# A change to a kernel

A Trainium2 kernel in raw Bass. Each change is traced through the code before it is run; then its result is given, and at the end why.

## The inputs

From the reference program:

~~~python
D_MODEL = 1024
BATCH = 1
SEQ = 512
DEPTH = 2
CHUNK = 64
N_META = 16
Q_BLOCK = 128
N_MIXERS = 3
NEG_INF = -1e30
REL_BUCKETS = 32
REL_MAX_DIST = 128
REL_HEADS = 16
D_FF = 2816
A_HEADS = 8
A_HD = 64
A_VD = 2 * A_HD
B_HEADS = 16
B_Q_RANK = 256
B_KV_RANK = 256
B_VD = 64
IDX_HEADS = 8
IDX_DIM = 64
TOPK_MAX = 256
C_Q_HEADS = 16
C_KV_HEADS = 2
C_GROUP = C_Q_HEADS // C_KV_HEADS
C_HD = 64
WINDOW = 128
WINDOW_CHUNKS = -(-WINDOW // CHUNK)
C_BEHIND = WINDOW_CHUNKS * CHUNK
DEPTH_2 = 1
HEAD_DIM = 64
ATTN_PATTERNS = ((128, 1), (512, 4), (2048, 16))
N_PATTERNS = 3
HEADS_PER_PATTERN = 4
N_ATTN_HEADS = N_PATTERNS * HEADS_PER_PATTERN
ATTN_WIDTH = N_ATTN_HEADS * HEAD_DIM
ATTN_OUT_WIDTH = HEADS_PER_PATTERN * HEAD_DIM
N_KEYS = ATTN_PATTERNS[0][0] // ATTN_PATTERNS[0][1] + 1
REL_MAX_DIST_2 = 2048
SSM_GROUP = 16
SSM_STATE = 64
SSM_WIDTH = 512
SSM_GROUPS = SSM_WIDTH // SSM_GROUP
DT_MIN = 1e-3
DT_MAX = 1e-1
MEM_LEN = 256
XATTN_HEADS = 4
XATTN_HEAD_DIM = 128
def setup_inputs(seed=0):
    out = dict(first_inputs(seed))
    for name, value in second_inputs(seed + 1).items():
        if name != "x":
            out[name + "_2"] = value
    return out
def setup_inputs(seed=0):
    import zlib
    import numpy as np
    out = dict(_drawn_inputs(seed))
    spreads = {}
    factors = {'a_lambda': 3.415,
     'b_q_norm': 8.0,
     'ffn1_norm_2': 8.0,
     'mix_norm_2': 8.0,
     'ssm_a_re_2': 64.0,
     'ssm_a_im_2': 35.472,
     'ssm_log_dt_2': 41.12,
     'ssm_b_re_2': 52.808,
     'ssm_b_im_2': 50.616,
     'ssm_c_re_2': 51.896,
     'ssm_c_im_2': 50.04,
     'mem_norm_2': 8.0,
     'ffn2_norm_2': 24.288,
     'final_norm_2': 7.944,
     'rel_table_2': 3.618}
    for name, (base, spread) in spreads.items():
        noise = np.random.default_rng([zlib.crc32(name.encode()), seed]).standard_normal(out[name].shape)
        drawn = base * np.exp(spread * noise) if base else spread * noise
        out[name] = __import__('jax').numpy.asarray(drawn.astype(out[name].dtype))
    for name, factor in factors.items():
        out[name] = (out[name] * factor).astype(out[name].dtype)
    return out
~~~

## The kernel

This version passes the check below. Parts that the changes do not touch are left out, as marked.

~~~python
import math
from contextlib import ExitStack
import numpy as np
import concourse.bass as bass
from concourse import mybir
F32 = mybir.dt.float32
F32R = mybir.dt.float32r
I32 = mybir.dt.int32
ALU = mybir.AluOpType
ACT = mybir.ActivationFunctionType
AX = mybir.AxisListType
P = 128
D = 1024
KC = D // P
META = 16
SEQ = 512
TOK = META + SEQ
CHUNK = 64
F_FF = 2816
FC = F_FF // P
HEADS = 16
BUCKETS = 32
QT = SEQ // P
A_HEADS = 8
B_HEADS = 16
# ... lines 26 to 40 left out
DIL_LEN = D0 + 2 * D1
FFN_SEMS = (
    "w0 w1 f0 f1 f2 f3 f4 f5 rounded split x_hi x_lo squared sq_on summed rooted up_mm up_free up_gate "
# ... lines 44 to 50 stand in the diff
        "summed h_var rooted qk_on v_turn v_nat scored logits expd weighed turned pt_there "
        "pv_mm o_sq o_sum o_root o_on m_scored m_logits m_expd m_weighed m_turned m_pt m_pv m_sq m_sum m_root "
        "m_on oh ol_p ol_d hm lm added"),
    "fb_": FFN_SEMS,
    "b_": (
        "c_bw uq0 uq1 uq2 uv_there"),
    "bl_": (
        "there_g there_i there_cq there_kv there_q sq_a sq_d summed rooted normed idx_mm cq_mm kv_mm took "
        "gained kidx_sum q_sums kv_sum kidx_root q_mean q_root kv_root weighed kidx_on ckv_on qidx_mm"),
    "l_": (
        "q_mm q_ev squared added_sq ssq_mm i_mm relued i_added v_mm v_ev u_mean u_root scored logits expd "
        "weights turned pt_ready pv_mm mixed wo0 wo1 o_mm o_added"),
    "fd_": FFN_SEMS,
    "t_": "loaded",
    "s_": (
        "c_in w0 w1 w2 w3 rounded split x_hi x_lo sq_a summed rooted normed chunk_mm u_ready b_wid c_wid b_turned "
# ... lines 67 to 80 left out
def build(nc, x_t, meta_t, mem_t, bias_onehot, dil_onehot, rel_bias, dil_table, gains, wi, wo, w_out,
          a_qkv, a_lambda, a_qk_gain, a_subln, b_in, b_idx, b_uq, b_qidx, b_uv, b_gains,
          s_u, s_a, s_b, s_c, s_d, d_qkv, x_qkv, gate_w, merge_w, out):
    top = ExitStack()
    with top:
        def sb(ctx, name, shape, dt=F32):
            return ctx.enter_context(nc.sbuf_tensor(name, shape, dt))
        armed = {}
        def arm(pool, *tags):
            for tag in tags:
                hold = ExitStack()
                armed[tag] = hold, [hold.enter_context(nc.semaphore(tag + n)) for n in STAGE_SEMS[tag].split()]
                for s in armed[tag][1]:
                    pool.sem_clear(s)
                for s in armed[tag][1]:
                    pool.sem_inc(s, 1)
        def sems(ctx, tag):
            hold, got = armed.pop(tag)
            ctx.callback(hold.close)
            return got
        with nc.Block() as block:
            @block.gpsimd
            def _(pool):
                arm(pool, "c_")
        acc = top.enter_context(nc.psum_tensor("acc", [P, 8, 512], F32))
        h = sb(top, "h", [P, KC, TOK])
        ident = sb(top, "ident", [P, P])
        ones = sb(top, "ones", [P, P])
        ones64 = sb(top, "ones64", [P, P])
        gain = sb(top, "gain", [P, 11, KC])
        eps_t = sb(top, "eps_t", [P, 1])
        EARLY_COLS = 4 * P
        first_w = sb(top, "first_w", [P, EARLY_COLS])
# ... lines 114 to 116 left out
        near_rows = nc.dram_tensor("near_rows", (SLOTS, P, D0), F32, kind="Internal").ap()
        wide_rows = nc.dram_tensor("wide_rows", (2, SLOTS, P, D1), F32, kind="Internal").ap()
# ... lines 119 to 124 stand in the diff
        def fetch_first(sp, layer):
            sp.dma_start(first_w[:, :], wi[layer, 0][:, 0:EARLY_COLS]).then_inc(first_there, 16)
# ... lines 127 to 129 left out
        turns_stored = top.enter_context(nc.semaphore("turns_stored"))
        gates_stored = [top.enter_context(nc.semaphore(f"gates_stored{n}")) for n in range(GATES_HELD)]
        opening = ExitStack()
        held = [sb(opening, "fa_xh", [P, KC, TOK], F32R), sb(opening, "fa_xl", [P, KC, TOK], F32R),
                sb(opening, "fa_raw", [P, 4, KC * P]), sb(opening, "fa_wh", [P, 4, KC * P], F32R),
                sb(opening, "fa_wl", [P, 4, KC * P], F32R)]
# ... lines 136 to 142 stand in the diff
            d_onehot = sb(st, "d_onehot", [BUCKETS + 1, DIL_LEN])
# ... lines 144 to 150 stand in the diff
            with nc.Block() as block:
                @block.sync
# ... lines 153 to 170 stand in the diff
                            act.wait_ge(part_there[k // 2], 17)
                        act.activation(held[0][:, k, :], h[:, k, :], ACT.Copy, scale=gain[:, 0, k:k + 1]).then_inc(x_hi, 1)
                    act.wait_ge(first_there, 16)
                    act.activation(held[3][:, 0, 0:EARLY_COLS], first_w[:, :], ACT.Copy).then_inc(w_hi, 1)
                @block.gpsimd
                def _(pool):
                    pool.memset(ones[:, :], 1.0)
                    pool.memset(eps_t[:, :], EPS)
                    pool.memset(ident[:, :], 0.0).then_inc(zeroed, 1)
                    pool.wait_ge(zeroed, 2)
# ... lines 181 to 184 left out
                def _(dve):
# ... lines 186 to 189 left out
                    dve.memset(d_table[BUCKETS:BUCKETS + 1, :], MASKED).then_inc(filled, 1)
                    def take_bias(n):
                        a, w = cuts_b[n]
                        dve.wait_ge(vec_mm, 1 + n + 1)
                        dve.tensor_copy(bias_v[:, a:a + w], acc[0:HEADS, n, 0:w]).then_inc(vec_ev, 1)
                    def take_dil(n):
                        a, w = cuts_d[n]
                        dve.wait_ge(vec_mm, 1 + len(cuts_b) + n + 1)
                        dve.tensor_copy(dil_v[:, a:a + w], acc[0:12, len(cuts_b) + n, 0:w]).then_inc(vec_ev, 1)
                    def rest_of_x(k):
                        dve.wait_ge(x_hi, 1 + k + 1)
                        dve.scalar_tensor_tensor(held[1][:, k, :], h[:, k, :], gain[:, 0, k:k + 1],
# ... lines 202 to 223 stand in the diff
        def replicate_heads(sp, n):
            if n == 0:
# ... lines 226 to 235 left out
        onward_there = [top.enter_context(nc.semaphore(f"onward_there{n}")) for n in range(2)]
# ... lines 237 to 241 left out
        def ffn_stage(tag, at, n, parts, following, beside=(), ahead=None, held=None, onward=None, store=None, scratch=None):
            pieces = split_tokens(n)
# ... lines 244 to 250 left out
            last_part = len(parts) - 1
            with ExitStack() as st:
# ... lines 253 to 263 left out
                if not scratch:
                    scratch = sb(st, tag + "scratch", [P, 6, n])
                sq = scratch[:, 0:2, :]
                ssum, rstd, gate, prod = (scratch[:, 2 + k, :] for k in range(4))
                silu = gate
                made = X_AHEAD if store else 0
                (w0, w1, f0, f1, f2, f3, f4, f5, rounded, split, x_hi, x_lo, squared, sq_on, summed, rooted, up_mm,
                 up_free, up_gate, up_silu, up_prod, g_hi, g_lo, dn_mm, dn_h) = sems(st, tag)
                landed = [w0, w1]
                first_landed = [[f0, f1, f2, f3], [f4, f5]]
# ... lines 274 to 288 left out
                with nc.Block() as block:
                    @block.sync
                    def _(sp):
                        if store:
# ... lines 293 to 299 stand in the diff
                            ahead.load(sp)
                        for p, (layer, g) in enumerate(parts):
                            more = beside if p == 0 else ()
                            if p:
                                for b in range(2):
                                    sp.wait_ge(split, loads_done(p, b - 2))
                                    sp.dma_start(raw[:, b, :], wi[layer, b]).then_inc(landed[b], 16)
                            for part in more:
                                n_ = part[0]
                                sp.wait_ge(split, piece_done(n_, FIRST[n_] - 1) if n_ < 2 else loads_done(0, n_))
                                sp.dma_start(raw[:, n_ % 2, :], wi[layer, n_ + 2]).then_inc(landed[n_ % 2], 16)
                                for copy, which in part[1:]:
                                    copy(sp, which)
                            if p == 0 and not more:
                                for b in range(2):
                                    sp.wait_ge(split, piece_done(b, FIRST[b] - 1))
                                    sp.dma_start(raw[:, b, :], wi[layer, b + 2]).then_inc(landed[b], 16)
# ... lines 317 to 327 left out
                        if onward:
                            for b in range(2):
                                sp.wait_ge(split, loads_done(last_part, FC + 2 * KC - 2 + b))
# ... lines 331 to 415 left out
                    def _(act):
# ... lines 417 to 419 left out
                        def round_piece(b, j):
                            if (b, j) == (0, 0):
                                act.wait_ge(first_there, 16 * len(fetched))
                            else:
                                act.wait_ge(first_landed[b][j], 17)
                            act.activation(wh[:, b, piece(b, j)], piece_of_raw(b, j), ACT.Copy).then_inc(rounded, 1)
                        def round_x(p, k):
                            act.activation(xh[:, k, :], h[:, k, at:at + n], ACT.Copy,
                                           scale=gain[:, parts[p][1], k:k + 1]).then_inc(x_hi, 1)
                        def square(p, k):
                            if p or k >= 2:
                                act.wait_ge(sq_on, 1 + (KC - 1) * p + max(k - 2, min(k // 2, 1)))
                            act.activation(sq[:, k % 2, :], h[:, k, at:at + n], ACT.Square).then_inc(squared, 1)
                        def root(p):
                            act.wait_ge(summed, 1 + p + 1)
                            act.activation(folded(rstd[:, :], n), acc[:, up_base(p, 1) + 2:up_base(p, 1) + 2 + np_, 0:wide],
                                           ACT.Sqrt, scale=1.0 / D, bias=eps_t[:, :]).then_inc(rooted, 1)
                        def chunk(p, i, b, size):
# ... lines 438 to 441 left out
                            act.activation(silu[:, :], gate[:, :], ACT.Silu).then_inc(up_silu, 1)
# ... lines 443 to 445 left out
                        def round_onward_x(k):
                            act.activation(xh[:, k, :], h[:, k, at:at + n], ACT.Copy,
                                           scale=gain[:, onward.gain, k:k + 1]).then_inc(x_hi, 1)
# ... lines 449 to 451 left out
                            act.activation(wh[:, 0, j * KC * P:(j + 1) * KC * P], raw[:, 0, j * KC * P:(j + 1) * KC * P],
                                           ACT.Copy).then_inc(rounded, 1)
# ... lines 454 to 459 stand in the diff
                            for k in range(1, 4):
                                round_x(0, k)
                        for k in range(4, 6):
                            round_x(0, k)
                        round_piece(0, 1)
                        for k in range(6, KC):
                            round_x(0, k)
                        round_piece(0, 2)
                        round_piece(0, 3)
                        if store:
# ... lines 470 to 476 left out
                        for p in range(len(parts)):
# ... lines 478 to 483 left out
                            for c in range(KC):
                                for b in range(2):
# ... lines 486 to 488 left out
                                    elif p < last_part and b == 0:
                                        act.wait_ge(dn_mm, 1 + 2 * KC * p + 2 * c + b + 1)
                                        round_weights(b, UP, slot_landed(p + 1, 0))
                                    elif p == last_part and onward and b == 0:
                                        act.wait_ge(dn_mm, 1 + 2 * KC * p + 2 * c + b + 1)
                                        for j in range(2):
                                            round_onward_weights(j)
                                if p < last_part:
# ... lines 497 to 502 stand in the diff
                                    if c < KC - 1:
                                        square(p + 1, c)
                                elif c < KC - 1:
                                    act.wait_ge(dn_h, 1 + 1 + KC * p + c + 1)
                                    square(p + 1, c)
                            if p < last_part:
                                round_weights(1, UP, slot_landed(p + 1, 0))
                    @block.vector
                    def _(dve):
# ... lines 512 to 519 left out
                        def rest_of_x(p, k):
                            dve.wait_ge(x_hi, 1 + KC * p + k + 1)
                            dve.scalar_tensor_tensor(xl[:, k, :], h[:, k, at:at + n], gain[:, parts[p][1], k:k + 1],
                                                     xh[:, k, :].bitcast(F32), ALU.mult,
                                                     ALU.subtract).then_inc(x_lo, 1)
# ... lines 525 to 552 left out
                        def rest_of_onward_x(k):
                            dve.wait_ge(x_hi, 1 + KC * len(parts) + k + 1)
# ... lines 555 to 557 left out
                        def rest_of_onward_weights(j):
                            dve.wait_ge(rounded, loads_done(last_part, FC + 2 * KC - 1) + j + 1)
                            cols = slice(j * KC * P, (j + 1) * KC * P)
                            dve.tensor_tensor(wl[:, 0, cols], raw[:, 0, cols], wh[:, 0, cols].bitcast(F32),
                                              ALU.subtract).then_inc(split, 1)
                        dve.sem_inc(dn_h, 1)
# ... lines 564 to 569 stand in the diff
                            for k in range(1, 4):
                                rest_of_x(0, k)
                        for k in range(4, 6):
                            rest_of_x(0, k)
                        split_piece(0, 1)
                        for k in range(6, KC):
                            rest_of_x(0, k)
# ... lines 577 to 637 left out
        def diff_stage(held):
# ... lines 639 to 642 left out
            with ExitStack() as st:
# ... lines 644 to 648 left out
                sq = sb(st, "a_sq", [P, 2, TOK])
# ... lines 650 to 676 left out
                (c_in, c_bw, c_dot, c_exp, w0, w1, w2, w3, rounded, split, sq_a, nsum, varied, tok_mm, tok_root, tok_on, proj_mm,
                 ev_q, ev_v, summed, h_var, rooted, qk_on, v_turn, v_nat, scored, logits, expd, weighed,
                 turned, pt_there, pv_mm, o_sq, o_sum, o_root, o_on, m_scored, m_logits, m_expd, m_weighed, m_turned,
                 m_pt, m_pv, m_sq, m_sum, m_root, m_on, oh, ol_p, ol_d, hm, lm, added) = sems(st, "a_")
                there = [w0, w1, w2, w3]
                pieces = split_tokens(TOK)
# ... lines 683 to 690 left out
                def made(c):
# ... lines 692 to 700 left out
                with nc.Block() as block:
                    @block.sync
                    def _(sp):
# ... lines 704 to 717 left out
                        for c in range(RING + MADE, NW):
                            sp.wait_ge(split, made(c - RING))
# ... lines 720 to 722 left out
                    def _(pool):
                        def split_weights(c):
                            pool.wait_ge(rounded, made(c))
# ... lines 726 to 737 left out
                    def _(pe):
# ... lines 739 to 747 left out
                        def projected(n, s, halves=(0, 1)):
                            c = 3 * n + s
                            if c >= MADE:
                                pe.wait_ge(split, made(c))
# ... lines 752 to 755 left out
                        def sums(n):
                            pe.wait_ge(ev_q, 1 + 2 * n + 2)
                            if n == 0:
                                pe.wait_ge(tok_root, 2)
                            if n >= 2:
                                pe.wait_ge(o_sq, 1 + n - 1)
                                pe.wait_ge(o_root, 1 + n - 1)
                            for s in range(2):
                                pe.matmul(acc[:, N_BANK + s, :], ones64[:, :], sq[:, s, META:], start=True, stop=True)
                            pe.matmul(acc[:, O_BANK, 256:256 + 2 * META], ones64[:, :], sq[:, :, 0:META],
                                      start=True, stop=True).then_inc(summed, 1)
# ... lines 767 to 942 left out
                    def _(act):
# ... lines 944 to 1057 left out
                        act.activation(om[:, 1, :], acc[:, 0, 0:P], ACT.Sqrt, scale=1.0 / P,
                                       bias=eps_t[:, :]).then_inc(m_root, 1)
# ... lines 1060 to 1070 left out
                    def _(dve):
                        def logit(n, t):
# ... lines 1073 to 1089 left out
                            else:
                                dve.drain()
                                dve.sem_inc(logits, 1)
# ... lines 1093 to 1144 left out
                        dve.reciprocal(rtok[0:META, QT:QT + 1], rtok[0:META, QT:QT + 1]).then_inc(tok_on, 1)
# ... lines 1146 to 1224 left out
        def dsa_stage():
            with ExitStack() as st:
                mix = sb(st, "b_mix", [P, KC, SEQ])
                bw = sb(st, "b_bw", [P, HEADS, TOK])
                ckv = sb(st, "b_ckv", [P, 2, TOK])
# ... lines 1230 to 1232 left out
                g_lat = sb(st, "b_g_lat", [P, 3, 2])
# ... lines 1234 to 1237 left out
                c_bw, uq0, uq1, uq2, uv_there = sems(st, "b_")
# ... lines 1239 to 1243 left out
        def latents(st, ckv, g_lat, widx, eps_q, uv, bw, c_bw, early, uq_there, uv_there):
# ... lines 1245 to 1251 left out
            sq = sb(st, "b_sq", [P, 5, TOK])
            rk = sb(st, "b_rk", [P, TOK])
            rkv = sb(st, "b_rkv", [P, TOK])
            mean_q = sb(st, "b_mean_q", [P, QT])
            s_q = sb(st, "b_s_q", [P, QT])
            qidx, kidx, _, _, _, qn, w_uq = early_parts(early)
            (there_g, there_i, there_cq, there_kv, there_q, sq_a, sq_d, summed, rooted, normed, idx_mm, cq_mm,
             kv_mm, took, gained, kidx_sum, q_sums, kv_sum, kidx_root, q_mean, q_root, kv_root, weighed, kidx_on, ckv_on,
             qidx_mm) = sems(st, "bl_")
            pieces = split_tokens(TOK)
# ... lines 1262 to 1265 left out
            QIDX_BANK = (5, 2, 3, 0)
            with nc.Block() as block:
                @block.sync
                def _(sp):
                    sp.dma_start(w_i[:, :], b_idx).then_inc(there_i, 16)
                    sp.dma_start(g_lat[:, :, :], b_gains).then_inc(there_g, 16)
# ... lines 1272 to 1274 left out
                    sp.dma_start(uv[:, :, :], b_uv.rearrange("h p n -> p h n")).then_inc(uv_there, 16)
# ... lines 1276 to 1279 left out
                def _(pe):
# ... lines 1281 to 1297 left out
                    def latent(c, bank):
                        for b, (a, n) in enumerate(pieces):
# ... lines 1300 to 1305 left out
                    pe.wait_ge(took, 1 + 2)
                    for b, (a, n) in enumerate(pieces):
                        last = pe.matmul(acc[0:64, 2 + b, 0:n], ones[0:64, 0:64], sq[0:64, 4, a:a + n],
                                         start=True, stop=True)
                    last.then_inc(kidx_sum, 1)
# ... lines 1311 to 1316 stand in the diff
                        for c in range(2):
                            last = pe.matmul(acc[:, 4, i:i + 1], sq[:, c, i * P:(i + 1) * P], ones[:, 0:1],
                                             start=c == 0, stop=c == 1)
                    last.then_inc(q_sums, 1)
                    def index_queries(c):
                        for k in range(2):
                            last = pe.matmul(acc[:, QIDX_BANK[c], :], wq_v[:, k, c * P:(c + 1) * P], qn[:, k, :],
                                             start=k == 0, stop=k == 1)
                        last.then_inc(qidx_mm, 1)
                    pe.wait_ge(there_q, 17)
                    index_queries(0)
# ... lines 1328 to 1339 stand in the diff
                    act.activation(nsq[:, 0, :], h[:, KC - 1, :], ACT.Square).then_inc(sq_a, 1)
                    act.wait_ge(summed, 2)
                    act.activation(folded(rstd[:, :], TOK), acc[:, 6:6 + np_, 0:wide], ACT.Sqrt,
                                   scale=1.0 / D, bias=eps_t[:, :]).then_inc(rooted, 1)
                    act.wait_ge(idx_mm, 2)
                    act.activation(folded(kx[0:72, :], TOK), acc[0:72, 2:2 + np_, 0:wide], ACT.Copy).then_inc(took, 1)
                    act.activation(folded(sq[0:64, 4, :], TOK), acc[0:64, 2:2 + np_, 0:wide],
                                   ACT.Square).then_inc(took, 1)
                    act.wait_ge(gained, 2)
                    for c in range(2):
                        act.wait_ge(cq_mm, 1 + c + 1)
                        act.activation(qn[:, c, :], acc[:, 4 + c, :], ACT.Copy, scale=g_lat[:, 0, c:c + 1]
                                       ).then_inc(took, 1)
                        act.activation(sq[:, c, 0:SEQ], acc[:, 4 + c, :], ACT.Square).then_inc(took, 1)
                    act.wait_ge(kidx_sum, 2)
                    act.activation(folded(rk[0:64, :], TOK), acc[0:64, 2:2 + np_, 0:wide], ACT.Sqrt,
                                   scale=1.0 / 64, bias=eps_t[0:64, :]).then_inc(kidx_root, 1)
                    for c, bank in enumerate((6, 0)):
                        act.wait_ge(kv_mm, 1 + c + 1)
# ... lines 1359 to 1374 stand in the diff
                    dve.reciprocal(rstd[:, :], rstd[:, :])
                    dve.drain()
# ... lines 1377 to 1380 left out
                    dve.tensor_scalar(g_lat[:, 2, :], g_lat[:, 2, :], RANK ** -0.5, None, ALU.mult).then_inc(gained, 1)
                    dve.wait_ge(kidx_root, 2)
                    dve.reciprocal(rk[0:64, :], rk[0:64, :])
                    dve.drain()
                    for u in range(2):
                        dve.tensor_tensor(kidx[64 * u:64 * u + 64, :], kx[0:64, :], rk[0:64, :], ALU.mult)
# ... lines 1387 to 1392 stand in the diff
                    dve.drain()
                    dve.scalar_tensor_tensor(
# ... lines 1395 to 1407 stand in the diff
            mean_u = sb(st, "l_mean_u", [P, QT, B_HEADS])
            rq = sb(st, "l_rq", [P, QT, B_HEADS])
# ... lines 1410 to 1412 left out
            qidx, kidx, act_r, sq, sq_sum, qn, w_uq = early_parts(early)
# ... lines 1414 to 1421 left out
            (q_mm, q_ev, squared, added_sq, ssq_mm, i_mm, relued, i_added, v_mm, v_ev, u_mean, u_root, scored, logits,
             expd, weights, turned, pt_ready, pv_mm, mixed, wo0, wo1, o_mm, o_added) = sems(st, "l_")
# ... lines 1424 to 1427 left out
            STEPS_ = [(hd, t) for hd in range(B_HEADS) for t in range(NT)]
            LAST = len(STEPS_)
            jobs, of_tile = [], []
            for i in range(QT):
                keys = WIDTHS[i]
                cuts = [(a, min(keys, a + w)) for w in ((keys if keys <= BANK else keys // 2),) for a in range(0, keys, w)]
# ... lines 1434 to 1444 stand in the diff
            O_BANK = 6
            OUT_BANK = (0, 1)
            v_jobs = [(j, half) for j in range(-1, QT) for half in range(2)]
# ... lines 1448 to 1451 left out
            with nc.Block() as block:
                @block.sync
                def _(sp):
                    for hd in range(3, B_HEADS):
                        sp.wait_ge(q_mm, 1 + hd - 2)
                        sp.dma_start(w_uq[:, hd % 3, :], b_uq[hd]).then_inc(uq_there[hd % 3], 16)
                    sp.wait_ge(ssq_mm, 1 + B_HEADS)
# ... lines 1459 to 1473 left out
                def _(pe):
# ... lines 1475 to 1484 left out
                    def sums(hd):
                        pe.wait_ge(added_sq, 1 + hd + 1)
                        for t in range(NT):
                            last = pe.matmul(acc[:, 7, B_HEADS * t + hd:B_HEADS * t + hd + 1], sq_sum[:, hd % 2, t * P:(t + 1) * P],
                                             ones[:, 0:1], start=True, stop=True)
                        last.then_inc(ssq_mm, 1)
                    def index_scores(n):
                        i, hd, a, b = jobs[n]
                        hs = slice(64 * (hd % 2), 64 * (hd % 2) + 64)
                        if n >= 3:
                            pe.wait_ge(relued, 1 + n - 2)
                        pe.matmul(acc[:, I_BANK[n % 3], 0:b - a], qidx[hs, hd // 2, i * P:(i + 1) * P],
                                  kidx[hs, a:b], start=True, stop=True).then_inc(i_mm, 1)
                    def values(n):
                        j, half = v_jobs[n]
                        rows, at = (META, 0) if j < 0 else (P, META + j * P)
                        if n >= 2:
                            pe.wait_ge(v_ev, 1 + n - 1)
                        for r in range(2):
                            last = pe.matmul(acc[0:rows, V_BANK[n % 2], :], ckv[:, r, at:at + rows],
                                             uv[:, 8 * half:8 * half + 8, r * 64:(r + 1) * 64],
                                             start=r == 0, stop=r == 1)
                        last.then_inc(v_mm, 1)
# ... lines 1508 to 1540 left out
                    for hd in range(B_HEADS):
                        for n in range(*INDEX_AT.get(hd, (0, 0))):
                            index_scores(n)
# ... lines 1544 to 1556 stand in the diff
                        hd, t = STEPS_[g]
                        turn(g)
# ... lines 1559 to 1562 left out
                    outputs(B_HEADS - 1)
# ... lines 1564 to 1574 left out
                def _(act):
                    def relu(n):
# ... lines 1577 to 1580 left out
                        act.activation(act_r[:, n % 4, 0:b - a], acc[:, I_BANK[n % 3], 0:b - a], ACT.Relu,
                                       scale=64 ** -0.5).then_inc(relued, 1)
                    def take_query(hd):
# ... lines 1584 to 1587 left out
                        act.activation(sq[:, hd % 2, :, :], acc[:, b0:b0 + 2, :], ACT.Square).then_inc(squared, 1)
# ... lines 1589 to 1592 left out
                    def take_values(n):
                        j, half = v_jobs[n]
                        cols = slice(512 * half, 512 * half + 512)
                        act.wait_ge(v_mm, 1 + n + 1)
                        if j < 0:
                            act.activation(valm[:, cols], acc[0:META, V_BANK[n % 2], :], ACT.Copy).then_inc(v_ev, 1)
                        else:
                            act.activation(vals[:, j, cols], acc[:, V_BANK[n % 2], :], ACT.Copy).then_inc(v_ev, 1)
# ... lines 1601 to 1616 left out
                    def store(hd):
# ... lines 1618 to 1620 left out
                                       ).then_inc(mixed, 1)
                    for hd in range(B_HEADS):
# ... lines 1623 to 1633 stand in the diff
                        spread(g)
                        if t == 1 and hd:
                            store(hd - 1)
                        if g + 3 < LAST:
                            exps(g + 3)
                    store(B_HEADS - 1)
                @block.vector
                def _(dve):
                    for n, (i, hd, a, b) in enumerate(jobs):
                        keys = WIDTHS[i]
                        score = mb[:, i, 0:keys]
                        dve.wait_ge(relued, 1 + n + 1)
# ... lines 1646 to 1665 left out
                    dve.wait_ge(ssq_mm, 1 + B_HEADS)
# ... lines 1667 to 1718 left out
        class RotationTables:
# ... lines 1720 to 1725 left out
            def __init__(self, st):
# ... lines 1727 to 1732 left out
                self.loaded, = sems(st, "t_")
            def load(self, sp):
                sp.dma_start(self.v[:, self.RE, :], s_a[:, 0, :]).then_inc(self.loaded, 16)
                sp.dma_start(self.v[:, self.IM, :], s_a[:, 1, :]).then_inc(self.loaded, 16)
                sp.dma_start(self.v[:, self.LOG_DT, :], s_a[:, 2, :]).then_inc(self.loaded, 16)
            def work(self, pool):
# ... lines 1739 to 1778 left out
                pool.wait_ge(self.loaded, 49)
# ... lines 1780 to 1865 left out
        def scan_stage(st, xn, xh, xl, ring, yg, tables):
# ... lines 1867 to 1900 left out
            with nc.Block() as block:
# ... lines 1902 to 1954 left out
                def _(pe):
# ... lines 1956 to 1966 left out
                    def gate(n):
# ... lines 1968 to 2018 left out
                def _(act):
# ... lines 2020 to 2035 left out
                    def gate(n):
# ... lines 2037 to 2054 left out
                def _(dve):
# ... lines 2056 to 2092 left out
                    def rest_of_x(k):
                        dve.wait_ge(x_hi, 1 + k + 1)
                        dve.tensor_tensor(xl[:, k, :], xn[:, k, :], xh[:, k, :].bitcast(F32),
                                          ALU.subtract).then_inc(x_lo, 1)
# ... lines 2097 to 2158 left out
        def heads_stage(st, xn, xh, xl, ring, yg, at_, xa):
# ... lines 2160 to 2226 left out
            with nc.Block() as block:
# ... lines 2228 to 2432 left out
                def _(act):
# ... lines 2434 to 2456 left out
                    def values(u):
                        kind, n = u
                        act.wait_ge(v_turn, 1 + at_turn[u] + 1)
                        if kind == "v01":
                            to = v01[:, n % 2, :, :].rearrange("p c x -> p (c x)")
                        elif kind == "v2":
                            to = v2[:, n // 2, :, :].rearrange("p c x -> p (c x)")
                        else:
                            to = xv[:, n % 2, :]
                        act.activation(to, acc[:, V_BANK, 0:MEM if kind == "xkv" else SEQ], ACT.Copy
                                       ).then_inc(v_there, 1)
# ... lines 2468 to 2658 left out
        def out_stage(yg, at_, xa):
# ... lines 2660 to 2662 left out
            RING, HELD = 3, 2
            PARTS = {"yg": (yg, 4, 0), "at": (at_, 2, 4), "xa": (xa, 4, 6)}
            with ExitStack() as st:
# ... lines 2666 to 2677 left out
                there, gates_there, first_landed = [w0, w1, w2], [t0, t1], [w0, f1, f2, f3]
# ... lines 2679 to 2684 left out
                with nc.Block() as block:
# ... lines 2686 to 2804 left out
                    def _(dve):
# ... lines 2806 to 2817 left out
                        for c in range(KC):
                            b = c % 2
                            gate = gates[:, c % HELD, :, :]
# ... lines 2821 to 2844 left out
        ffn_stage("fa_", 0, TOK, [(0, 0)], ["a_"],
                  beside=[(n, (replicate_heads, n)) for n in range(HEADS // 2)]
                  + [(HEADS // 2 + n, (replicate_slot, n)) for n in range(SLOTS)], held=held, onward=to_diff,
                  store=store_vectors, scratch=scratch)
# ... lines 2849 to 2858 left out
        with ExitStack() as st:
            y = sb(st, "y_out", [P, KC, SEQ])
            sq = sb(st, "fin_sq", [P, SEQ])
# ... lines 2862 to 2928 left out
def arrays_of(_np, i):
# ... lines 2930 to 2940 left out
    wi = _np.stack([_np.stack([w.reshape(KC, P, 2, FC, P)[:, :, :, f].transpose(1, 0, 2, 3).reshape(P, -1)
# ... lines 2942 to 2962 left out
    st = lambda v: v.reshape(SC, P).T
# ... lines 2964 to 3007 left out
~~~

## The check

Each version is built for the chip and then run in the instruction-level simulator with its race detector on. The run must end, and the outputs must be finite and agree with the reference within bounds. A version can fail by a data race, a semaphore race, a deadlock, NaN or inf, wrong values, a read of memory that it has not written, or a refusal by the build. The simulator fills memory that was never written with NaN and refuses most reads of bytes that still belong to an earlier tile. The race detector takes semaphore waits and drains, with what follows from them, as order. Queue order serves between TensorE's matmuls and transposes, except in the row-tile case below; on another engine it does not order a compute instruction's write after an earlier compute instruction's read, whatever the distance. It also counts as data races, when nothing orders them, two engines on one PSUM bank and 32-partition quadrant, reads included; two matmuls from different row tiles of one tiling mode into one bank and quadrant; and two Pool instructions in which different Q7 cores both read or both write the same 16 partitions, the cores being counted from each operand's start partition. A wait on an engine's compute instruction covers its earlier compute instructions. Most reads of SBUF or PSUM bytes last written under another tensor's name are refused, padding included.

## Change 1, to the kernel above

~~~diff
--- before.py
+++ after.py
@@ -44,7 +44,7 @@
     "up_silu up_prod g_hi g_lo dn_mm dn_h")
 STAGE_SEMS = {
     "c_": (
-        "loaded filled vec_mm vec_ev zeroed moved p0 p1 p2 p3 x_hi w_hi"),
+        "loaded loaded_d filled vec_mm vec_ev zeroed moved p0 p1 p2 p3 x_hi w_hi"),
     "fa_": FFN_SEMS,
     "a_": (
         "c_in c_bw c_dot c_exp w0 w1 w2 w3 rounded split sq_a nsum varied tok_mm tok_root tok_on proj_mm ev_q ev_v "
@@ -119,6 +119,7 @@
         bias_there = top.enter_context(nc.semaphore("bias_there"))
         dil_there = top.enter_context(nc.semaphore("dil_there"))
         first_there = top.enter_context(nc.semaphore("first_there"))
+        second_there = top.enter_context(nc.semaphore("second_there"))
         vec_stored = top.enter_context(nc.semaphore("vec_stored"))
         gate_dram = nc.dram_tensor("gate_scratch", (3 * KC, P, SEQ), F32, kind="Internal").ap()
         fetched = []
@@ -136,7 +137,7 @@
         rest = ExitStack()
         scratch = sb(rest, "fa_scratch", [P, 6, TOK])
         vectors = scratch[:, :, :].rearrange("p a t -> p (a t)")
-        X_AHEAD = 4
+        X_AHEAD = 2
         with ExitStack() as st:
             onehot = sb(st, "onehot", [BUCKETS, BIAS_LEN])
             table = sb(st, "table", [BUCKETS, HEADS])
@@ -144,7 +145,7 @@
             d_table = sb(st, "d_table", [BUCKETS + 1, 12])
             bias_v = vectors[0:HEADS, 0:BIAS_LEN]
             dil_v = vectors[0:12, 2 * TOK:2 * TOK + DIL_LEN]
-            loaded, filled, vec_mm, vec_ev, zeroed, moved, p0, p1, p2, p3, x_hi, w_hi = sems(st, "c_")
+            loaded, loaded_d, filled, vec_mm, vec_ev, zeroed, moved, p0, p1, p2, p3, x_hi, w_hi = sems(st, "c_")
             part_there = [p0, p1, p2, p3]
             cuts_b = [(i, min(512, BIAS_LEN - i)) for i in range(0, BIAS_LEN, 512)]
             cuts_d = [(i, min(512, DIL_LEN - i)) for i in range(0, DIL_LEN, 512)]
@@ -153,18 +154,23 @@
                 def _(sp):
                     sp.dma_start(table[:, :], rel_bias).then_inc(loaded, 16)
                     sp.dma_start(onehot[:, :], bias_onehot).then_inc(loaded, 16)
-                    sp.dma_start(d_table[0:BUCKETS, :], dil_table).then_inc(loaded, 16)
-                    sp.dma_start(d_onehot[:, :], dil_onehot).then_inc(loaded, 16)
+                    sp.dma_start(d_table[0:BUCKETS, :], dil_table).then_inc(loaded_d, 16)
+                    sp.dma_start(d_onehot[:, :], dil_onehot).then_inc(loaded_d, 16)
                     sp.dma_start(gain[:, :, :], gains).then_inc(moved, 16)
                     sp.dma_start(h[:, :, 0:META], meta_t).then_inc(moved, 16)
                     for n in range(4):
                         sp.dma_start(h[:, 2 * n:2 * n + 2, META:TOK], x_t[:, 2 * n:2 * n + 2, :]).then_inc(part_there[n], 16)
                         if n == 0:
                             fetch_first(sp, 0)
+                            sp.dma_start(held[2][:, 0, EARLY_COLS:2 * EARLY_COLS],
+                                         wi[0, 0][:, EARLY_COLS:2 * EARLY_COLS]).then_inc(second_there, 16)
+                    sp.wait_ge(moved, 33)
                     for n in range(4):
                         sp.wait_ge(part_there[n], 17)
                 @block.scalar
                 def _(act):
+                    act.wait_ge(zeroed, 2)
+                    act.activation(scratch[0:1, 5, 0:1], eps_t[0:1, :], ACT.Copy)
                     act.wait_ge(moved, 33)
                     for k in range(X_AHEAD):
                         if k % 2 == 0:
@@ -202,22 +208,22 @@
                                                  held[0][:, k, :].bitcast(F32), ALU.mult, ALU.subtract)
                     for n in range(len(cuts_b)):
                         take_bias(n)
-                    for n in range(len(cuts_d) - 1):
-                        take_dil(n)
-                        rest_of_x(n)
-                    for k in range(len(cuts_d) - 1, X_AHEAD):
-                        rest_of_x(k)
-                    take_dil(len(cuts_d) - 1)
+                    take_dil(0)
+                    rest_of_x(0)
+                    rest_of_x(1)
+                    take_dil(1)
                     dve.wait_ge(w_hi, 2)
                     dve.tensor_tensor(held[4][:, 0, 0:EARLY_COLS], first_w[:, :],
                                       held[3][:, 0, 0:EARLY_COLS].bitcast(F32), ALU.subtract)
+                    take_dil(2)
                 @block.tensor
                 def _(pe):
-                    pe.wait_ge(loaded, 65)
-                    pe.wait_ge(filled, 2)
+                    pe.wait_ge(loaded, 33)
                     for n, (a, w) in enumerate(cuts_b):
                         pe.matmul(acc[0:HEADS, n, 0:w], table[:, :], onehot[:, a:a + w],
                                   start=True, stop=True).then_inc(vec_mm, 1)
+                    pe.wait_ge(loaded_d, 33)
+                    pe.wait_ge(filled, 2)
                     for n, (a, w) in enumerate(cuts_d):
                         pe.matmul(acc[0:12, len(cuts_b) + n, 0:w], d_table[:, :], d_onehot[:, a:a + w],
                                   start=True, stop=True).then_inc(vec_mm, 1)
@@ -293,7 +299,10 @@
                             store(sp)
                         for b in range(2):
                             for j in range(FIRST[b]):
-                                if (b, j) != (0, 0):
+                                if store and (b, j) == (0, 1):
+                                    sp.wait_ge(second_there, 16)
+                                    sp.sem_inc(first_landed[0][1], 16)
+                                elif (b, j) != (0, 0):
                                     sp.dma_start(raw[:, b, piece(b, j)], wi[parts[0][0], b][:, piece(b, j)]
                                                  ).then_inc(first_landed[b][j], 16)
                         if ahead:
@@ -454,6 +463,8 @@
                         if store:
                             act.sem_inc(x_hi, made)
                             act.sem_inc(rounded, 1)
+                            for k in range(made, 4):
+                                round_x(0, k)
                         else:
                             round_x(0, 0)
                             round_piece(0, 0)
@@ -497,6 +508,10 @@
                                     act.wait_ge(dn_h, 1 + 1 + KC * p + c + 1)
                                     round_x(p + 1, c)
                                     square(p + 1, c)
+                                if p == last_part and c == KC - 3:
+                                    act.activation(gate[:, 0:1], eps_t[:, :], ACT.Sqrt)
+                                if p < last_part:
+                                    pass
                                 elif onward:
                                     act.wait_ge(dn_h, 1 + 1 + KC * p + c + 1)
                                     round_onward_x(c)
@@ -564,6 +579,8 @@
                         if store:
                             dve.sem_inc(x_lo, made)
                             dve.sem_inc(split, 1)
+                            for k in range(made, 4):
+                                rest_of_x(0, k)
                         else:
                             rest_of_x(0, 0)
                             split_piece(0, 0)
@@ -1311,6 +1328,12 @@
                     pe.wait_ge(rooted, 2)
                     latent(1, 0)
                     pe.wait_ge(took, 1 + 6)
+                    pe.wait_ge(took, 1 + 10)
+                    for b, (a, n) in enumerate(pieces):
+                        for c in range(2):
+                            last = pe.matmul(acc[:, 6 + b, 0:n], ones[:, :], sq[:, 2 + c, a:a + n],
+                                             start=c == 0, stop=c == 1)
+                    last.then_inc(kv_sum, 1)
                     for i in range(QT):
                         pe.transpose(acc[:, 4, 64 + 8 * i:72 + 8 * i], kx[64:72, META + i * P:META + (i + 1) * P],
                                      ident[64:72, 64:72])
@@ -1328,12 +1351,6 @@
                     pe.wait_ge(kidx_root, 2)
                     index_queries(1)
                     index_queries(2)
-                    pe.wait_ge(took, 1 + 10)
-                    for b, (a, n) in enumerate(pieces):
-                        for c in range(2):
-                            last = pe.matmul(acc[:, 6 + b, 0:n], ones[:, :], sq[:, 2 + c, a:a + n],
-                                             start=c == 0, stop=c == 1)
-                    last.then_inc(kv_sum, 1)
                     index_queries(3)
                 @block.scalar
                 def _(act):
@@ -1359,16 +1376,14 @@
                         src = acc[:, bank:bank + np_, 0:wide]
                         act.activation(folded(ckv[:, c, :], TOK), src, ACT.Copy).then_inc(took, 1)
                         act.activation(folded(sq[:, 2 + c, :], TOK), src, ACT.Square).then_inc(took, 1)
-                    act.wait_ge(q_mean, 2)
-                    act.activation(s_q[:, :], mean_q[:, :], ACT.Sqrt).then_inc(q_root, 1)
-                    for c in range(3):
-                        act.wait_ge(qidx_mm, 1 + c + 1)
-                        act.activation(qidx[:, c, :], acc[:, QIDX_BANK[c], :], ACT.Copy)
                     act.wait_ge(kv_sum, 2)
                     act.activation(folded(rkv[:, :], TOK), acc[:, 6:6 + np_, 0:wide], ACT.Sqrt,
                                    scale=1.0 / RANK, bias=eps_t[:, :]).then_inc(kv_root, 1)
-                    act.wait_ge(qidx_mm, 5)
-                    act.activation(qidx[:, 3, :], acc[:, QIDX_BANK[3], :], ACT.Copy)
+                    act.wait_ge(q_mean, 2)
+                    act.activation(s_q[:, :], mean_q[:, :], ACT.Sqrt).then_inc(q_root, 1)
+                    for c in range(4):
+                        act.wait_ge(qidx_mm, 1 + c + 1)
+                        act.activation(qidx[:, c, :], acc[:, QIDX_BANK[c], :], ACT.Copy)
                 @block.vector
                 def _(dve):
                     dve.wait_ge(rooted, 2)
@@ -1387,6 +1402,13 @@
                     dve.wait_ge(q_sums, 2)
                     dve.tensor_scalar(mean_q[:, :], acc[:, 4, 0:QT], 1.0 / RANK, EPS, ALU.mult,
                                       ALU.add).then_inc(q_mean, 1)
+                    dve.wait_ge(kv_root, 2)
+                    dve.reciprocal(rkv[:, :], rkv[:, :])
+                    dve.drain()
+                    for c in range(2):
+                        last = dve.scalar_tensor_tensor(ckv[:, c, :], ckv[:, c, :], g_lat[:, 1, c:c + 1], rkv[:, :],
+                                                        ALU.mult, ALU.mult)
+                    last.then_inc(ckv_on, 1)
                     dve.wait_ge(q_root, 2)
                     dve.reciprocal(s_q[:, :], s_q[:, :])
                     dve.tensor_scalar(eps_q[:, :], mean_q[:, :], EPS, None, ALU.mult)
@@ -1395,13 +1417,6 @@
                         widx[:, :, :], acc[:, 4, 64:64 + QT * IDX_HEADS].rearrange("p (i h) -> p i h", i=QT),
                         IDX_HEADS ** -0.5, s_q[:, :].unsqueeze(2).to_broadcast([P, QT, IDX_HEADS]),
                         ALU.mult, ALU.mult).then_inc(weighed, 1)
-                    dve.wait_ge(kv_root, 2)
-                    dve.reciprocal(rkv[:, :], rkv[:, :])
-                    dve.drain()
-                    for c in range(2):
-                        last = dve.scalar_tensor_tensor(ckv[:, c, :], ckv[:, c, :], g_lat[:, 1, c:c + 1], rkv[:, :],
-                                                        ALU.mult, ALU.mult)
-                    last.then_inc(ckv_on, 1)
         def latent_heads(st, ckv, vals, valm, g_lat, widx, eps_q, mb, mix, uv, bw, c_bw, early, uq_there, uv_there):
             q_all = sb(st, "l_q_all", [P, 2 * B_HEADS, SEQ])
             top8 = sb(st, "l_top8", [P, 8])
@@ -1434,11 +1449,12 @@
                 of_tile.append(len(jobs))
                 jobs += [(i, hd, a, b) for hd in range(IDX_HEADS) for a, b in cuts]
             of_tile.append(len(jobs))
-            AHEAD = 6
+            AHEAD = 4
             INDEX_AT = {0: (0, of_tile[1]), 2: (of_tile[1], of_tile[1] + AHEAD), 3: (of_tile[1] + AHEAD, of_tile[2]),
                         5: (of_tile[2], of_tile[2] + AHEAD), 7: (of_tile[2] + AHEAD, of_tile[3]),
                         10: (of_tile[3], of_tile[3] + AHEAD), 11: (of_tile[3] + AHEAD, of_tile[3] + 9),
                         12: (of_tile[3] + 9, len(jobs))}
+            VALUES_FIRST = 2
             I_BANK = (4, 5, 6)
             V_BANK = (5, 6)
             T_BANK = (5, 7)
@@ -1544,13 +1560,15 @@
                         query(hd)
                         if hd:
                             sums(hd - 1)
+                    pe.wait_ge(relued, 1 + len(jobs))
+                    pe.wait_ge(uv_there, 17)
+                    for n in range(VALUES_FIRST):
+                        values(n)
+                    sums(B_HEADS - 1)
                     pe.wait_ge(q_ev, 1 + B_HEADS)
-                    pe.wait_ge(relued, 1 + len(jobs))
                     for t in range(NT):
                         scores(t)
-                    sums(B_HEADS - 1)
-                    pe.wait_ge(uv_there, 17)
-                    for n in range(len(v_jobs)):
+                    for n in range(VALUES_FIRST, len(v_jobs)):
                         values(n)
                     pe.wait_ge(v_ev, 1 + len(v_jobs))
                     for g in range(LAST):
@@ -1623,11 +1641,14 @@
                         for n in range(*INDEX_AT.get(hd, (0, 0))):
                             relu(n)
                         take_query(hd)
+                    for n in range(VALUES_FIRST):
+                        take_values(n)
                     act.wait_ge(u_mean, 2)
                     act.activation(rq[:, :, :], mean_u[:, :, :], ACT.Sqrt).then_inc(u_root, 1)
-                    for n in range(len(v_jobs)):
+                    for n in range(VALUES_FIRST, len(v_jobs) - 3):
                         take_values(n)
                     for g in range(3):
+                        take_values(len(v_jobs) - 3 + g)
                         exps(g)
                     for g in range(LAST):
                         hd, t = STEPS_[g]
~~~

### Trace

1. Hunks in order.
 - `STAGE_SEMS["c_"]` and the unpack gain `loaded_d`; a top-level semaphore `second_there` is added.
 - `X_AHEAD` goes from 4 to 2, which also sets `made`.
 - Opening block: two DMAs move to `loaded_d`; a DMA into `held[2][:, 0, 512:1024]` is added; SP waits on `moved`; ScalarE does a dummy Copy into `scratch[0:1, 5, 0:1]`; VectorE's takes are written out; PE's waits are split.
 - `ffn_stage`: the load of piece (0,1) becomes a wait plus `sem_inc(f1, 16)` under `store`; rounds and splits for k = 2, 3 are added; a dummy Sqrt writes `gate[:, 0:1]`.
 - `latents`: the kv sum (banks 6, 7) moves up on PE, ScalarE and VectorE.
 - `latent_heads`: `AHEAD` 4, `VALUES_FIRST` 2; values 0 and 1 (banks 5, 6) move before `sums(15)`, and the last three takes are mixed with `exps`.

2. `loaded`, `loaded_d`. The unpack matches the name order. Each semaphore starts at 1 and gets two DMAs of 16, so the full count is 33, and PE waits 33 on each. The bias matmuls read only `table` and `onehot`, both under `loaded`. The dilation matmuls read `d_table` rows 0 to 31 (`loaded_d`) and the masked row (`filled`, 2). The Trainium skill's DMA page says that only the full count means the data landed; both waits are full counts. Closed.

3. Dummy Copy. Is `eps_t` written first? Pool writes `eps_t`, then `pool.memset(ident...).then_inc(zeroed, 1)`; `act.wait_ge(zeroed, 2)` covers the earlier memset. Does the target meet the vectors? Plane 5 starts at flat column 2640. `dil_v` starts at 1056, so it reaches 2640 only if `DIL_LEN` exceeds 1584. Its definition rests on omitted D0 and D1. The hand-written takes 0, 1, 2 match `cuts_d` only if it has three entries, that is 1025 to 1536 columns; in that case the vectors end at 2592 or lower. The same hidden value settles both points; no printed line contradicts three cuts.

4. VectorE in the opening block. `rest_of_x(0)` and `(1)` wait `x_hi` 2 and 3; ScalarE makes exactly k = 0, 1, both under `part_there[0]`. `w_hi` 2 follows them. PE needs nothing from `take_dil`, as each cut has its own bank. `take_dil(2)` at the end delays only the block's end. No cycle.

5. `second_there`. It is not in an armed list, like `first_there`, whose wait is also 16, so a zero start is the existing convention. The DMA writes columns 512 to 1023 of `held[2]` slot 0. Is that piece (0,1)? A `wi` row flattens KC by 2 by P = 2048 columns; b = 0 has four pieces f0 to f3 of 512, and `EARLY_COLS` is piece 0. Flat columns 512 to 1023 are therefore piece 1, and in `[P, 4, 1024]` they are slot 0's upper half. The `raw` view is left out, but `raw[:, 0, cols]` with two 1024-wide pieces agrees with it.

6. The signal for piece 1. SP waits 16 on `second_there` and then adds 16 to f1, 1 to 17. ScalarE's `round_piece(0, 1)` waits `first_landed[0][1]` at 17, and VectorE's split follows `rounded`. The chain runs from DMA to SP to ScalarE to VectorE. f1 has no other increment in that stage, since the `elif` skips its DMA. Only the stage with `store` takes this branch. Ordered.

7. `made` = 2. ScalarE adds 2 to `x_hi` (3), then rounds k = 2 (4) and k = 3 (5), then 4 to 7 (9). VectorE's `rest_of_x(0, 2)` waits 1+2+1 = 4 and `(0, 3)` waits 5; both agree. `x_lo` also reaches 9, as before. Is `h` there for k = 2, 3? SP waited on all four `part_there` and on `moved` before the opening block ended.

8. Dummy Sqrt into `gate`. Suspicion: `gate` is also `silu`, read by VectorE and earlier read and written by ScalarE. At c = 5 of the last part ScalarE has passed `dn_h` for c = 4: the `onward` arm waits it every c, and the last arm waits it for c < 7. That `dn_h` comes from VectorE during the down projection, after its silu products, and VectorE had waited `up_silu` for those. So old reads on both engines precede the write. The `if p < last_part: pass` keeps the `elif` chain valid. Some VectorE lines are left out; no printed one uses `gate` after the up phase.

9. `latents`, PE. `took` counts 2 (kx), 4 (cq), 4 (kv), so 1+10 means ScalarE has read banks 6, 7 and 0, 1 and written `sq[:, 2:4]`. The sums then overwrite 6 and 7 safely. Does the earlier wait close a cycle? Before those four takes ScalarE needs `gained`, `cq_mm`, `kidx_sum` and `kv_mm`. VectorE gives `gained` early. `kidx_sum` and `latent(1, 0)` stand before the new wait; the other latent is not in the printed tail, so it lies in omitted earlier lines. None needs later PE work.

10. PSUM afterwards. Transposes and q sums use bank 4, whose cq data was read by `took` 7. Index queries use 5, 2, 3, 0. Banks 2 and 3 follow `kidx_root`; bank 0 needs `took` 11, now waited still earlier. ScalarE reads 6, 7 for `rkv` while PE is elsewhere, and VectorE reads 4 after `q_sums`. No bank is shared at once.

11. `latents`, ScalarE and VectorE. ScalarE: `kv_sum`, `kv_root`, `q_mean`, `q_root`, queries 0 to 3 at 2 to 5. VectorE: `q_mean`, wait `kv_root`, `ckv`, wait `q_root`. ScalarE's `kv_root` depends on PE only, and `q_mean` precedes VectorE's new wait; no cycle. `kv_root` covers ScalarE's writes of `ckv` and `rkv`; `dve.drain()` orders the reciprocal before its use. `mean_q` and `s_q` remain ordered by `q_root`.

12. `AHEAD` = 4. With widths that reach 528 in the last tile only, `of_tile` is 0, 8, 16, 24, 40. Ranges become 0-8, 8-12, 12-16, 16-20, 20-24, 24-28, 28-33, 33-40: complete and ascending. PE and ScalarE read the same table, so their order agrees.

13. Values 0 and 1. Banks 5 and 6 were index banks; `relued` 1+len(jobs) releases them. `uv_there` 17 covers `uv`, and `ckv` was finished in the previous block. ScalarE takes both before `u_mean`, after all its relus. `values(2)` waits `v_ev` 2, which the first take gives. `sums(15)` uses bank 7 and needs `added_sq` from ScalarE squares already issued. `sums` no longer follows the explicit `q_ev` wait; any user of `ssq_mm` still has query 15 behind it through `squared`.

14. Interleaved takes: can they deadlock? `v_jobs` has 10 entries. ScalarE takes 2 to 6, then 7, `exps(0)`, 8, `exps(1)`, 9, `exps(2)`. PE issues `scores(0..3)` before `values(2)`; NT is 4, as the sums cover 512 columns. So steps 0 and 1 are scored without any later take, and `u_root` is given before. `values(9)` waits for 8 takes, `v_ev` 9, which take 7 supplies before `exps(0)`. PE's final wait 11 needs take 9, hence logits 0 and 1. VectorE's loop is omitted, but those logits need scores and `u_root`; `turn(0)` would matter only if logit 1 followed a transpose, and the printed transpose consumer `spread(g)` is on ScalarE. No cycle follows.

15. Weighing. The riskiest new access is the ScalarE write to `gate`, closed by the previous c's `dn_h` wait. The riskiest wait is the mix of takes and `exps`, closed by `scores` standing before `values(2)`. What remains open rests on omitted lines: the count of `cuts_d` and VectorE's attention loop. Nothing printed fails; the forecast is a pass.

Verdict before the run: it passes the check (chance of passing: 80 in 100).

### Result

The version passed the check. It also gave the right result on a Trainium2 chip.

## Why change 1 passed

A near version read memory that it had not written, or went out of bounds:

~~~text
RuntimeError: Attempt to read data for sbuf tensor fa_xh (id: 13) accessed memory that's uninitialized
~~~

From that version to this one:

~~~diff
--- before.py
+++ after.py
@@ -464,4 +464,6 @@
                             act.sem_inc(x_hi, made)
                             act.sem_inc(rounded, 1)
+                            for k in range(made, 4):
+                                round_x(0, k)
                         else:
                             round_x(0, 0)
@@ -578,4 +580,6 @@
                             dve.sem_inc(x_lo, made)
                             dve.sem_inc(split, 1)
+                            for k in range(made, 4):
+                                rest_of_x(0, k)
                         else:
                             rest_of_x(0, 0)
~~~

The change lowers `X_AHEAD` from 4 to 2. The opening block then writes only `held[0][:, k, :]` (`fa_xh`) and `held[1][:, k, :]` for k = 0 and 1, and in the stage with `store`, `made = X_AHEAD if store else 0` becomes 2.

The common code after the branch starts at `for k in range(4, 6)`. Planes 2 and 3 therefore have no writer for this part unless the `store` branch supplies one. The added `for k in range(made, 4): round_x(0, k)` on ScalarE and `rest_of_x(0, k)` on VectorE are those writers.

The counts also close: `act.sem_inc(x_hi, made)` takes `x_hi` from 1 to 3, rounds 2 and 3 bring it to 5, and rounds 4 to 7 bring it to 9. VectorE's wait `1 + KC * p + k + 1` asks 4 for k = 2 and 5 for k = 3.

The near version differs only by lacking these two loops, and its run stopped with `Attempt to read data for sbuf tensor fa_xh` on uninitialized memory. The message names no plane or reader; planes 2 and 3 of `fa_xh` are the likely bytes. The rule that decides is the check's refusal of a read of memory never written.

The trace in hindsight. The forecast was right. Step 7 decided it: it counted `x_hi` and `x_lo` with the new loops, though it did not say that planes 2 and 3 would otherwise have no writer.

Step 3 rested on the left-out `D0` and `D1` behind `DIL_LEN`, steps 5 and 6 on the left-out `raw` view and piece cuts, step 8 on left-out VectorE lines, step 12 on assumed widths, and step 14 on the omitted VectorE attention loop. The pass settles these doubts for the simulator: the target of the dummy Copy, the three takes, the `gate` write and the mix of takes and `exps` raised no fault. The chip run gave the right result too.

To carry over. When a constant that says how many planes an earlier block prepares is lowered, check that the later stage writes every plane no longer prepared, on each engine and for each buffer, and recount the semaphore values that stand in for the skipped work.
